# A change to a kernel

A Trainium2 kernel in raw Bass. Each change is traced through the code before it is run; then its result is given, and at the end why.

## The inputs

From the reference program:

~~~python
D_MODEL = 1024
BATCH = 1
SEQ = 256
DEPTH = 1
DEC_BATCH = 8
DEC_SEQ = 1
PAST_LEN = 2048
PAGE_SIZE = 128
SSD_HEADS = 16
SSD_HEADDIM = 64
SSD_D = SSD_HEADS * SSD_HEADDIM
SSD_GROUPS = 2
D_STATE = 128
CONV_W = 4
CONV_DIM = SSD_D + 2 * SSD_GROUPS * D_STATE
SSD_CHUNK = 64
HG_HEADS = 8
HG_DK = 128
HG_DV = 128
HG_D = HG_HEADS * HG_DV
HG_CHUNK = 32
D_MIX = SSD_D + HG_D
IN_SPLITS = (SSD_D, CONV_DIM, SSD_HEADS, HG_HEADS * HG_DK, HG_HEADS * HG_DK, HG_D, HG_D)
IN_COLS = sum(IN_SPLITS)
N_EGROUPS = 4
EXPERTS_PER_GROUP = 4
N_EXPERTS = N_EGROUPS * EXPERTS_PER_GROUP
EXPERT_FF = 512
TOP_K = 2
PLE_DIM = 256
EPS = 1e-6
kernel_name = 'hybrid_ssd_hgrn2_hmoe_decode_step'
~~~

The reference program's inputs, by name, type and shape:

~~~text
x_prompt: float32 [1, 256, 1024]
x_sample: float32 [8, 1, 1024]
state_ssm: float32 [1, 8, 16, 64, 128]
state_conv: float32 [1, 8, 3, 1536]
state_hgrn: float32 [1, 8, 8, 128, 128]
p_prompt: float32 [1, 1, 256, 256]
p_sample: float32 [1, 8, 1, 256]
norm_mix_w: float32 [1, 1024]
w_in: float32 [1, 1024, 6672]
conv_w: float32 [1, 4, 1536]
conv_b: float32 [1, 1536]
dt_bias: float32 [1, 16]
a_log: float32 [1, 16]
d_skip: float32 [1, 16]
ssd_norm_w: float32 [1, 1024]
lb_logits: float32 [2, 1024]
hg_norm_w: float32 [1, 1024]
w_out: float32 [1, 2048, 1024]
norm_ffn_w: float32 [1, 1024]
w_router_group: float32 [1, 1024, 4]
b_router_group: float32 [1, 4]
w_router_expert: float32 [1, 1024, 16]
b_router_expert: float32 [1, 4, 4]
w_exp_gate: float32 [1, 16, 1024, 512]
w_exp_up: float32 [1, 16, 1024, 512]
w_exp_down: float32 [1, 16, 512, 1024]
norm_ple_w: float32 [1, 1024]
w_ple_gate: float32 [1, 1024, 1024]
w_ple_proj: float32 [1, 256, 1024]
final_norm_w: float32 [1024]
~~~

## The kernel

This version passes the check below. Parts that the changes do not touch are left out, as marked.

~~~python
from contextlib import ExitStack
import concourse.bass as bass
import numpy as np
from concourse import mybir
ALU = mybir.AluOpType
ACT = mybir.ActivationFunctionType
AX = mybir.AxisListType
F32 = mybir.dt.float32
BF16 = mybir.dt.bfloat16
P = 128
D = 1024
NP_, NS = 256, 8
T = NP_ + NS
# ... lines 14 to 31 left out
PLE = 256
EPS = 1e-6
ARENA = 43400
TOK = [(0, 128), (128, 128), (256, 8)]
BIG = 1e30
C_Z, C_X, C_DT, C_Q = 0, SD, SD + CONV, SD + CONV + H
# ... lines 38 to 45 stand in the diff
LATE_ORDER = [k + 4 * half for k in range(4) for half in range(2)]
K_ID, K_CAUSAL, K_ONES, K_AFTER, K_LM, K_W4 = 0, 128, 256, 512, 640, 640 + 1024
K_IOTA = K_W4 + 4
K_TOK = K_IOTA + 384
K_EPS = K_TOK + 3
K_HALF = K_EPS + 1
K_N = K_HALF + 1
# ... lines 53 to 55 left out
def constants():
    i = np.arange(P)
    row, col = i[:, None], i[None, :]
    c = np.zeros((P, K_N), np.float32)
    c[:, K_ID:K_ID + P] = row == col
    c[:, K_CAUSAL:K_CAUSAL + P] = row <= col
    c[:, K_ONES:K_ONES + P] = 1.0
    c[:, K_ONES + P:K_ONES + 2 * P] = row <= col
    c[:, K_AFTER:K_AFTER + P] = row > col
    r, q = row % BLK, np.arange(BLK)[None, :]
    for a in range(NL - 1):
# ... lines 67 to 72 stand in the diff
    c[:, K_EPS] = EPS
    c[:, K_HALF] = i >= CAP
    return np.concatenate([c, np.zeros((P, ZEROS), np.float32)], axis=1)
class JobList:
    def __init__(self):
        self.at = {}
    def add(self, *name):
        self.at[name] = len(self.at)
    def __getitem__(self, name):
        return self.at[name if isinstance(name, tuple) else (name,)]
class PackedSems:
    def __init__(self, sem, k):
# ... lines 85 to 91 left out
        self.rows, self.sent = pair("rows"), pair("sent")
class ExpertSems:
    def __init__(self, sem, k):
# ... lines 95 to 102 left out
        self.rows, self.sent = pair("rows"), pair("sent")
def make_jobs():
# ... lines 105 to 122 left out
    for tt in range(2):
# ... lines 124 to 131 left out
            a.add("diff", q, part)
    for i in range(2):
        a.add("st", i)
    for tt in range(2):
        for half in range(2):
            a.add("vtok", tt, half)
# ... lines 138 to 145 stand in the diff
        if h == Y_NORM_AT:
            for g in range(G):
                a.add("yn", g)
        a.add("proj", P_Z + 2 * h)
        if h:
            for name in ("klt", "o", "sth"):
# ... lines 152 to 164 left out
    for tt in range(3):
# ... lines 166 to 176 left out
    for tt in range(3):
# ... lines 178 to 180 left out
def build(nc, ins, outs, consts):
# ... lines 182 to 196 left out
    with ctx:
        def sb(name, shape):
            return ctx.enter_context(nc.sbuf_tensor(name, shape, F32))
        def sem(name):
            return ctx.enter_context(nc.semaphore(name))
        K = sb("K", [P, K_N])
        ident = K[:, K_ID:K_ID + P]
        ones = K[:, K_ONES:K_ONES + P]
        eps = K[:, K_EPS:K_EPS + 1]
# ... lines 206 to 212 left out
        def carve(*shape, at=None):
            if at is not None:
                used[0] = at
            n = int(np.prod(shape))
            v = arena[:, used[0]:used[0] + n]
            used[0] += n
            assert used[0] <= ARENA, used[0]
            if len(shape) == 1:
                return v
            names = "abcd"[:len(shape)]
            return v.rearrange(f"p ({' '.join(names)}) -> p {' '.join(names)}",
                               **{c: s for c, s in zip(names, shape)})
# ... lines 225 to 229 left out
        vtok = carve(2, D)
# ... lines 231 to 243 left out
        xtok = carve(3, D, at=temp)
# ... lines 245 to 249 left out
        AM = carve(2, H, P, at=P_Z * T)
        bc23 = carve(2, 2 * G * N, at=(P_V + 4) * T)
        BCb = [bc01[:, 0], bc01[:, 1], bc23[:, 0], bc23[:, 1]]
        rows_a = vtok[:, :, :].rearrange("p a b -> p (a b)")
        tail, bcs = rows_a[:, 0:CONV], rows_a[0:NS, CONV:CONV + 2 * G * N]
        EMq = [EM, rows_a[:, 0:4 * 384].rearrange("p (h l) -> p h l", h=4)]
        QK = [carve(2, 8, NP_, at=decode)]
        R = carve(2, NP_)
        L = carve(2, NP_)
# ... lines 259 to 265 stand in the diff
        orow = carve(2 * DV)
        assert used[0] <= decode
        KL = [carve(2, NP_, at=KT * T), carve(2, NP_)]
        assert used[0] <= P_Q * T
        stage_h = carve(HH, DV, at=early)
        vb = carve(2, HH * DV)
# ... lines 272 to 276 left out
        GU = [carve(2, 4096, at=ring), carve(2, 4096, at=ring + 3 * 4096), W]
        DN = [carve(4096, at=ring + 2 * 4096), carve(4096, at=NPROJ * T - 4096), carve(4096, at=0)]
        def over_weights(p, k):
            return GU[p][:, k] if k < 2 else DN[p]
        htok = carve(3, D, at=4096)
# ... lines 282 to 300 left out
        o_xg = carve(2, D, at=NPROJ * T)
# ... lines 302 to 306 left out
        o_actT = carve(2, 4, P, at=0)
        o_OH = carve(OH_SLOTS * 3 * P // 2).bitcast(BF16).rearrange("p (u t s) -> p u t s", u=OH_SLOTS, t=3)
        assert used[0] <= 4096
        pairs = carve(3, 2, D, at=ring + 3 * 4096)
        pair_hot = carve(2, T, at=NPROJ * T + 8192 + 3 * E * RV)
        late_hot = sq_all[:, 4 * T:5 * T]
        assert used[0] <= ring
        gs = carve(2, T, at=0)
        fT = carve(KT, T, at=4096)
        WP = GU[2]
        wpp = carve(2, D, at=4096)
# ... lines 318 to 320 left out
        ple_in = ([K[:, K_AFTER + T * c:K_AFTER + T * (c + 1)] for c in range(4)] +
                  [sq_all[:, T * c:T * (c + 1)] for c in range(4)])
        ostage = carve(3, D, at=ring)
# ... lines 324 to 366 left out
        row_of = ctx.enter_context(nc.sbuf_tensor("rows", [P, 2, 3 * E], mybir.dt.uint32))
        first_at = ctx.enter_context(nc.sbuf_tensor("first_at", [P, 1], mybir.dt.uint32))
# ... lines 369 to 371 left out
        bank = [ctx.enter_context(nc.psum_tensor(f"bank{i}", [P, 512], F32)) for i in range(8)]
        a_full, a_took = sem("a_full"), sem("a_took")
        v_full, v_took = sem("v_full"), sem("v_took")
# ... lines 375 to 395 left out
        s1_new, s1_out = sem("s1_new"), [sem(f"s1_out{i}") for i in range(4)]
        xds_ready = sem("xds_ready")
        u1_ready, u1_used = sem("u1_ready"), sem("u1_used")
        store = sem("store")
        hg_sig, hg_fk = sem("hg_sig"), sem("hg_fk")
        drow_ready = sem("drow_ready")
# ... lines 402 to 408 stand in the diff
        s2_new, s2_out = sem("s2_new"), [sem("s2_out0"), sem("s2_out1")]
        u2_ready = sem("u2_ready")
        y_raw, gate_silu, sq_m, sd_m, mixed = (sem("y_raw"), sem("gate_silu"), sem("sq_m"), sem("sd_m"),
                                               sem("mixed"))
        r_in, r_exp = sem("r_in"), sem("r_exp")
        hrow_out = sem("hrow_out")
# ... lines 415 to 429 left out
        def _(eng):
            eng.dma_start(K[:, :], consts[:, 0:K_N]).then_inc(ld_k, 16)
            for i, (t0, n) in enumerate(TOK):
# ... lines 433 to 437 left out
            for g, c in enumerate(starts):
                if g >= 2:
                    eng.wait_ge(a_full, ja["proj", 4 * g - 5] + 1)
                eng.dma_start(W[:, g % 2].rearrange("p (k c) -> p k c", k=KT), w_in[:, :, c:c + 512]
                              ).then_inc(w_slot[g % 2], 16)
            def w_out_group(g):
                if g < 2:
                    eng.wait_ge(a_full, ja["proj", 4 * (11 + g) + 3] + 1)
                else:
                    eng.wait_ge(v_full, jv["mix", 2 * (g - 2) + 1] + 1)
# ... lines 448 to 451 left out
            def weights(m, t, ex, h, p, first):
                for k, (name, slot, full, used_by) in enumerate((
# ... lines 454 to 484 left out
            eng.wait_ge(v_full, jv["os", HH - 1] + 1)
# ... lines 486 to 489 left out
            eng.wait_ge(v_full, jv["ot"] + 1)
# ... lines 491 to 497 left out
            eng.wait_ge(v_full, jv["mix", 5] + 1)
            load_up(2)
            eng.wait_ge(v_full, jv["mix", KT - 1] + 1)
            load_gate(2)
            eng.wait_ge(hrow_out, 48)
            eng.wait_ge(main.rows[0], 16)
            load_down(2)
            ple_weights(ld_pp)
            def load_pairs():
# ... lines 507 to 509 left out
                for k in range(TOP_K):
                    r = pair_rows[k * T:(k + 1) * T]
                    eng.dma_start(pairs[:, 0:2, k], r[0:NP_].rearrange("(t p) d -> p t d", p=P)).then_inc(pair_in, 16)
                    eng.dma_start(pairs[0:NS, 2, k], r[NP_:T]).then_inc(pair_in, 16)
# ... lines 514 to 543 left out
            for tt, (t0, n) in enumerate(TOK):
                if tt == 1:
                    eng.wait_ge(v_took, jv["out", tt, 1] + 1)
# ... lines 547 to 552 left out
        def _(eng):
# ... lines 554 to 556 left out
            eng.dma_start(dtb, ins["dt_bias"][0:1].to_broadcast([P, H])).then_inc(ld_s, 16)
            eng.dma_start(alog, ins["a_log"][0:1].to_broadcast([P, H])).then_inc(ld_s, 16)
            eng.dma_start(wr[:, :, 0:4], ins["w_router_group"][0].rearrange("(k p) c -> p k c", p=P)).then_inc(ld_r, 16)
            eng.dma_start(wr[:, :, 4:20], ins["w_router_expert"][0].rearrange("(k p) c -> p k c", p=P)).then_inc(ld_r, 16)
            eng.dma_start(rb[:, 0:4], ins["b_router_group"][0:1].to_broadcast([P, 4])).then_inc(ld_r, 16)
# ... lines 562 to 572 left out
            def bc_load(b):
                eng.dma_start(BCb[b % 4], bc_rows[b:b + 1].to_broadcast([P, 2 * G * N])).then_inc(bcb_in[b % 4], 16)
            for b in range(4):
                s1_load(b)
            eng.wait_ge(v_took, jv["bcs"] + 1)
# ... lines 578 to 597 left out
            def vb_load(b):
                eng.dma_start(vb[:, b % 2], v_rows[b:b + 1].to_broadcast([P, HH * DV])).then_inc(vb_in[b % 2], 16)
# ... lines 600 to 614 left out
            for b in range(NS):
                s2_store(b)
                if b + 2 < NS:
                    vb_load(b + 2)
                    eng.wait_ge(v_full, jv["os", b] + 1)
# ... lines 620 to 630 left out
            eng.wait_ge(v_full, jv["mix", KT - 1] + 1)
            for p in range(2):
                eng.memset(xg[:, p], 0.0).then_inc(xg_clear, 1)
            def gather(m, t, base):
# ... lines 635 to 637 left out
                eng.indirect_dma_start(
                    out=o_xg[:, p], out_offset=None, in_=h_rows,
                    in_offset=bass.IndirectOffsetOnAxis(ap=row_of[:, 0, base + t:base + t + 1], axis=0),
                    bounds_check=T - 1, oob_is_err=False).then_inc(m.rows[p], 16)
# ... lines 642 to 654 left out
            def gather_halves(t):
# ... lines 656 to 658 left out
                at = row_of[:, 0, t:t + 1] if t else first_at[:, 0:1]
                eng.indirect_dma_start(
                    out=xg[:, p], out_offset=None, in_=h_halves,
                    in_offset=bass.IndirectOffsetOnAxis(ap=at, axis=0),
                    bounds_check=2 * T - 1, oob_is_err=False).then_inc(main.rows[p], 16)
# ... lines 664 to 682 left out
            eng.wait_ge(v_took, jv["idx"] + 1)
# ... lines 684 to 698 left out
        def _(eng):
# ... lines 700 to 707 left out
            def open_v(*name):
                n = jv[name]
                if n >= 4:
                    eng.wait_ge(v_took, n - 3)
                return bank[4 + n % 4]
            def norm_part(k, c):
# ... lines 714 to 716 left out
                if c == KT - 1:
                    last.then_inc(a_full, 1)
            eng.wait_ge(ld_k, 16)
            for ft in range(KT):
                ps = open_a("xT", ft)
                for i, (t0, n) in enumerate(TOK):
# ... lines 723 to 725 left out
                last.then_inc(a_full, 1)
            eng.wait_ge(ld_prm, 16 * 9)
            nc.tensor.transpose(open_v("prm")[:, 0:R_N], prow[0:R_N], ident[0:R_N, 0:R_N]).then_inc(v_full, 1)
            for ft in range(KT):
                norm_part(0, ft)
            def proj_tile(slot, j, first, n_bank, very_first=False):
# ... lines 732 to 738 left out
                last.then_inc(a_full, 1)
# ... lines 740 to 746 left out
            nc.tensor.transpose(open_v("prmD")[:, 0:KT], drow[0:KT], ident[0:KT, 0:KT]).then_inc(v_full, 1)
            ps = open_v("cst")
# ... lines 749 to 751 left out
            last.then_inc(v_full, 1)
# ... lines 753 to 755 left out
            ps = open_v("dt")
            for i, (t0, n) in enumerate(TOK):
                for k in range(KT):
                    last = mm(ps[0:n, H * i:H * i + H], hT[:, k, t0:t0 + n], wdt[:, k], start=(k == 0), stop=(k == KT - 1))
            last.then_inc(v_full, 1)
            proj_group(3)
            eng.wait_ge(silu_done, CT)
            ps = open_v("bcs")
            for j in range(4):
                last = nc.tensor.transpose(ps[0:NS, j * P:(j + 1) * P], CV[:, KT + j, NP_:T], ident)
            last.then_inc(v_full, 1)
            for g in range(G):
                ps = open_v("cb", g)
                mm(ps[:, 0:NP_], CV[:, KT + g, 0:P], CV[:, KT + G + g, 0:NP_], start=True, stop=True)
                mm(ps[:, NP_:384], CV[:, KT + g, P:NP_], CV[:, KT + G + g, P:NP_], start=True, stop=True
                   ).then_inc(v_full, 1)
            eng.wait_ge(dtx_ready, 2)
            ps = open_v("dts")
            for k, src in enumerate((dtx, eax)):
# ... lines 775 to 777 left out
            last.then_inc(v_full, 1)
# ... lines 779 to 783 left out
            last.then_inc(a_full, 1)
            ps = open_a("w")
            eng.wait_ge(dt_ready, 1)
            after = K[:, K_AFTER:K_AFTER + P]
# ... lines 788 to 790 left out
            mm(ps[:, 2 * H:3 * H], after, av[:, 0], start=True, stop=True).then_inc(a_full, 1)
            for i in range(3):
                ps = open_a("tail", i)
                for j in range(4):
                    last = nc.tensor.transpose(ps[0:11, j * P:(j + 1) * P], PR[:, 4 * i + j, NP_ - 3:T], ident)
                last.then_inc(a_full, 1)
            for tt in range(2):
                for half in range(2):
                    ps = open_v("xs", tt, half)
# ... lines 800 to 802 left out
                    last.then_inc(v_full, 1)
# ... lines 804 to 810 left out
            def diff(q):
                heads = slice(4 * q, 4 * q + 4)
                eng.wait_ge(am_ready, 2)
                for part, (w, tile) in enumerate(((after, 0), (after, 1), (ones, 1))):
                    ps = open_a("diff", q, part)
                    mm(ps[:, :].rearrange("p (h l) -> p h l", h=4), w, AM[:, tile, heads], start=True, stop=True
                       ).then_inc(a_full, 1)
            def y_pair(f):
                ps = open_v("y", f)
                eng.wait_ge(m_ready, 2 * f + 2)
                pair = [(slice(HD * i, HD * i + HD), slice(HD * (2 * f + i), HD * (2 * f + i) + HD),
                         EMq[f // 2 % 2][:, (2 * f + i) % 4]) for i in range(2)]
                for r, c, m in pair:
                    mm(ps[r, 0:NP_], xdt[:, 0, c], m[:, 0:NP_], start=True, stop=False, skip_group_check=True)
                for r, c, m in pair:
                    last = mm(ps[r, P:NP_], xdt[:, 1, c], m[:, NP_:384], start=False, stop=True, skip_group_check=True)
                last.then_inc(v_full, 1)
# ... lines 828 to 833 left out
            for i in range(2):
# ... lines 835 to 840 left out
                last.then_inc(a_full, 1)
            for tt in range(2):
                for half in range(2):
                    ps = open_a("vtok", tt, half)
# ... lines 845 to 847 left out
                    last.then_inc(a_full, 1)
            for f in range(KT - 2, KT):
                y_pair(f)
            for half in range(2):
                ps = open_a("vs", half)
                for j in range(4):
                    last = nc.tensor.transpose(ps[0:NS, j * P:(j + 1) * P], PR[:, P_V + 4 * half + j, NP_:T], ident)
                last.then_inc(a_full, 1)
# ... lines 856 to 873 stand in the diff
                for half in range(2):
                    eng.wait_ge(s2_new, HH * b + 4 * half + 4)
                    for i in range(4):
                        h = 4 * half + i
                        last = mm(ps[32 * i:32 * i + NS, DV * half:DV * half + DV], Qz[:, h, b], S2[:, b % 2, h],
                                  start=True, stop=True)
                last.then_inc(v_full, 1)
            def decode_turn():
                ps = open_v("ot")
                eng.wait_ge(v_took, jv["os", HH - 1] + 1)
                for half in range(2):
                    last = nc.tensor.transpose(ps[:, DV * half:DV * half + DV], orow[:, DV * half:DV * half + DV], ident)
                last.then_inc(v_full, 1)
            def head_out(h):
                hl = h % 2
                hc = slice(h * P, (h + 1) * P)
                ps = open_a("klt", h)
                eng.wait_ge(kl_ready, h // 2 + 1)
                for tt in range(2):
                    last = nc.tensor.transpose(ps[:, tt * P:(tt + 1) * P], KL[h // 2 % 2][:, hl, tt * P:(tt + 1) * P], ident)
# ... lines 894 to 899 stand in the diff
                ps = open_a("sth", h)
                eng.wait_ge(a_took, ja["klt", h] + 1)
                for tt in range(2):
                    last = mm(ps[:, 0:DV], klt[:, hl, tt], vtok[:, tt, hc], start=(tt == 0), stop=(tt == 1))
                last.then_inc(a_full, 1)
            for h in range(HH):
                levels(h)
                if h:
                    decode_out(h - 1)
                if h == Y_NORM_AT:
                    for g in range(G):
# ... lines 911 to 914 left out
                        last.then_inc(a_full, 1)
# ... lines 916 to 926 left out
            def mix(c, ks):
                g = c // 2
                s = (13 + g) % 2
                if 0 in ks:
# ... lines 931 to 933 left out
                    ps = open_v("mix", c)
# ... lines 935 to 941 left out
                if 15 in ks:
                    last.then_inc(v_full, 1)
# ... lines 944 to 947 left out
            for h in range(HH):
                ps = open_a("on", h)
                eng.wait_ge(sq_m, 2 + h // 4)
                mm(ps[:, 0:T], ones, osq[:, h], start=True, stop=True).then_inc(a_full, 1)
# ... lines 952 to 955 left out
            def router_part(k):
                ps = open_v("rlog") if k == 0 else bank[4 + jv["rlog"] % 4]
                eng.wait_ge(norm_done, KT + k + 1)
                last = mm(ps[0:20, 0:T], wr[:, k], hT[:, k], start=(k == 0), stop=(k == KT - 1))
                if k == KT - 1:
                    last.then_inc(v_full, 1)
            def turn_factors(ps, col):
                for i, (t0, n) in enumerate(TOK):
                    last = nc.tensor.transpose(ps[0:n, col + i:col + i + 1], rstd[0:1, 1, t0:t0 + n], ident[0:1, 0:1])
# ... lines 965 to 975 left out
            mm(ps[:, 0:T], ones, sq[:, 0], start=True, stop=True).then_inc(a_full, 1)
            def h_row(i, half):
# ... lines 978 to 981 left out
                last.then_inc(a_full, 1)
            for half in range(2):
                h_row(0, half)
            ps = open_v("rt")
            eng.wait_ge(v_took, jv["rlog"] + 1)
            for i, (t0, n) in enumerate(TOK):
                nc.tensor.transpose(ps[0:n, 20 * i:20 * i + 20], rstd[0:20, 0, t0:t0 + n], ident[0:20, 0:20])
            eng.wait_ge(a_took, ja["norm", 1] + 1)
            turn_factors(ps, 60).then_inc(v_full, 1)
# ... lines 991 to 993 left out
            def keep_busy(ps, times):
                for _ in range(times):
                    mm(ps[:, :], ident, K[:, 0:512], start=True, stop=True)
            eng.wait_ge(counting_ready, 1)
            eng.wait_ge(mt_ready, 2)
            ps = open_v("cnt")
            up_to, every = counting[:, 0:P], counting[:, P:2 * P]
            mm(ps[:, 0:4 * E], up_to, Mt[:, :, :], start=True, stop=False, skip_group_check=True)
            for i in range(3):
                last = mm(ps[:, E * (i + 1):4 * E].rearrange("p (t e) -> p t e", e=E), every,
                          Mt[:, i:i + 1].to_broadcast([P, 3 - i, E]), start=False, stop=(i == 2), skip_group_check=True)
            last.then_inc(v_full, 1)
            halves = [slice(CAP * c, CAP * c + CAP) for c in range(2)]
            ps = open_v("idx")
# ... lines 1008 to 1013 left out
            last.then_inc(v_full, 1)
            def table(name, first, turns):
                ps = open_v("tab", name)
# ... lines 1017 to 1022 left out
                last.then_inc(v_full, 1)
# ... lines 1024 to 1041 left out
            def turn_rows(m, t, h, p):
                eng.wait_ge(m.rows[p], h * 16 + 16)
# ... lines 1044 to 1122 left out
            def halves_rows(t):
                p = t % 2
                eng.wait_ge(main.rows[p], t // 2 * 16 + 16)
# ... lines 1126 to 1129 left out
            def halves_act(t):
# ... lines 1131 to 1134 left out
                else:
                    eng.wait_ge(v_took, jv["tab", 1] + 1)
# ... lines 1137 to 1230 left out
            for c in range(KT):
# ... lines 1232 to 1237 left out
                last.then_inc(v_full, 1)
# ... lines 1239 to 1252 left out
            for half in range(2):
                out_row(open_a("out", 0, half), 0, half).then_inc(a_full, 1)
            ps = open_v("sd")
            eng.wait_ge(a_took, ja["norm", 3] + 1)
            turn_factors(ps, 0).then_inc(v_full, 1)
            for half in range(2):
                out_row(open_v("out", 1, half), 1, half).then_inc(v_full, 1)
            for half in range(2):
                out_row(open_a("out", 2, half), 2, half).then_inc(a_full, 1)
        @block.scalar
        def _(eng):
            activation = nc.scalar.activation
            def full(*name):
                n = ja[name]
                eng.wait_ge(a_full, n + 1)
                return bank[n % 4]
            for r, name, rows in ((R_CW, "conv_w", 48), (R_CB, "conv_b", 12), (R_SN, "ssd_norm_w", 8),
# ... lines 1270 to 1274 left out
                eng.dma_start(prow[r:r + rows], src).then_inc(ld_prm, 16)
# ... lines 1276 to 1320 left out
            eng.wait_ge(v_full, jv["dts"] + 1)
# ... lines 1322 to 1341 left out
            for q in range(H // 4):
                if q == 1:
                    eng.wait_ge(tail_out, 32)
                if q >= 2:
                    eng.wait_ge(v_full, jv["y", 2 * (q - 2) + 1] + 1)
                em = EMq[q % 2]
                for part in range(3):
                    ps = full("diff", q, part)[:, :].rearrange("p (h l) -> p h l", h=4)
                    if part < 2:
                        activation(em[:, :, NP_ * part:NP_ * part + P], ps, ACT.Exp).then_inc(a_took, 1)
# ... lines 1352 to 1358 left out
            eng.wait_ge(v_full, jv["y", KT - 1] + 1)
# ... lines 1360 to 1364 left out
            eng.wait_ge(v_took, jv["y", KT - 1] + 1)
            for half in range(2):
                activation(vss[:, 512 * half:512 * half + 512], full("vs", half)[0:NS, :], ACT.Copy).then_inc(a_took, 1)
            def decode_kv(b):
                eng.wait_ge(vb_in[b % 2], 16 * (b // 2 + 1))
                for h in range(HH):
                    x = vb[:, b % 2, h * DV:(h + 1) * DV]
                    activation(x, x, ACT.Copy, scale=KK[:, h, NP_ + b:NP_ + b + 1]).then_inc(u2_ready, 1)
            def head_take(h):
                hl = h % 2
                if h == 0:
                    eng.wait_ge(st_out, 16)
                activation(klt[:, hl].rearrange("p a b -> p (a b)"), full("klt", h)[:, 0:NP_], ACT.Copy).then_inc(a_took, 1)
                activation(PR[:, P_F + h, 0:NP_], full("o", h)[:, 0:NP_], ACT.Copy).then_inc(a_took, 1)
# ... lines 1379 to 1399 left out
            eng.wait_ge(v_took, jv["ot"] + 1)
# ... lines 1401 to 1487 left out
            for c in range(KT):
                eng.wait_ge(v_took, jv["pg", c] + 1)
# ... lines 1490 to 1496 left out
            eng.wait_ge(v_took, jv["sd"] + 1)
# ... lines 1498 to 1503 left out
        def _(eng):
# ... lines 1505 to 1509 left out
            def full(*name):
                n = jv[name]
                eng.wait_ge(v_full, n + 1)
                return bank[4 + n % 4]
            def took(*name):
                eng.wait_ge(v_took, jv[name] + 1)
            def tt(out, a, b, op=ALU.mult):
                return nc.vector.tensor_tensor(out, a, b, op)
# ... lines 1518 to 1523 left out
            def col(r):
                return prm[:, r:r + 1]
            def spread(x, n):
                rows = x.shape[0]
                return x.rearrange("p (h o) -> p h o", o=1).to_broadcast([rows, x.shape[1], n])
            def weighted(c, job, row):
                took(job, c)
                ts(hT[:, c], xT[:, c], col(row + c), ALU.mult).then_inc(norm_done, 1)
# ... lines 1532 to 1534 left out
            def norm(k, row):
                eng.wait_ge(a_took, ja["norm", k] + 1)
                link(nc.vector.reciprocal(rstd[:, 0], rstd[:, 1]))
                for ft in range(KT):
                    stt(hT[:, ft], xT[:, ft], col(row + ft), rstd[:, 0], ALU.mult, ALU.mult).then_inc(norm_done, 1)
            nc.vector.tensor_copy(prm[:, 0:R_N], full("prm")[:, 0:R_N]).then_inc(v_took, 1)
# ... lines 1541 to 1549 left out
            nc.vector.tensor_copy(prm[:, R_N:R_N + KT], full("prmD")[:, 0:KT]).then_inc(v_took, 1)
            nc.vector.tensor_copy(convu.rearrange("p c b k -> p (c b k)"), full("cst")[:, 0:288]).then_inc(v_took, 1)
# ... lines 1552 to 1557 left out
            for c in range(CT):
                eng.wait_ge(a_took, ja["proj", c] + 1)
                raw, out = PR[:, c], CV[:, c]
                link(ts(out, raw, col(R_CW + 3 * CT + c), ALU.mult, col(R_CB + c), ALU.add))
                old = convu[:, c].rearrange("p b k -> p k b")
                for k in range(3):
                    s = 3 - k
                    stt(out[:, s:NP_], raw[:, 0:NP_ - s], col(R_CW + k * CT + c), out[:, s:NP_], ALU.mult, ALU.add)
                    last = stt(out[:, NP_:T], old[:, k], col(R_CW + k * CT + c), out[:, NP_:T], ALU.mult, ALU.add)
# ... lines 1567 to 1571 left out
            link(tt(dtr[:, 0:2], ps[:, 0:2 * H].rearrange("p (t h) -> p t h", h=H),
                    dtb.rearrange("p (o h) -> p o h", o=1).to_broadcast([P, 2, H]), ALU.add))
            tt(dtr[0:NS, 2], ps[0:NS, 2 * H:3 * H], dtb[0:NS], ALU.add).then_inc(v_took, 1)
# ... lines 1575 to 1588 left out
            stt(av, dtv, -1.0, aneg.rearrange("p (o h) -> p o h", o=1).to_broadcast([P, 3, H]),
# ... lines 1590 to 1594 left out
            causal = K[:, K_CAUSAL:K_CAUSAL + P].rearrange("p (o s) -> p o s", o=1).to_broadcast([P, H, P])
            nc.vector.tensor_copy(bcs, full("bcs")[0:NS, :]).then_inc(v_took, 1)
            for g in range(G):
                tt(CBm[:, g], full("cb", g)[:, 0:384], K[:, K_CAUSAL:K_CAUSAL + 384]).then_inc(v_took, 1)
            ps = full("dts")
            link(nc.vector.tensor_copy(DX, ps[:, 0:64].rearrange("p (f b) -> p b f", f=KT)))
            nc.vector.tensor_copy(EX, ps[:, 64:128].rearrange("p (f b) -> p b f", f=KT)).then_inc(v_took, 1)
            took("dts")
            tt(xds, CV[:, 0:KT, NP_:T].rearrange("p f b -> p b f"), DX).then_inc(xds_ready, 1)
            for i in range(2):
                for half in range(2):
                    tt(xdt[:, i, 512 * half:512 * half + 512].rearrange("p (h q) -> p h q", q=HD),
                       full("xs", i, half)[:, :].rearrange("p (h q) -> p h q", q=HD),
                       spread(dtv[:, i, 8 * half:8 * half + 8], HD)).then_inc(v_took, 1)
# ... lines 1609 to 1629 left out
            link(tt(DX, CV[:, 0:KT, NP_:T].rearrange("p f b -> p b f"),
                    prm[:, R_N:R_N + KT].rearrange("p (o f) -> p o f", o=1).to_broadcast([P, NS, KT])))
            eng.wait_ge(a_took, ja["tail", 2] + 1)
            link(tt(PR[:, 0:KT, NP_:T].rearrange("p f b -> p b f"), yss, DX, ALU.add))
# ... lines 1634 to 1643 left out
            def last_of(x, s):
                return x[:, :, :, s - 1:s].to_broadcast([P, 2, NP_ // (2 * s), s])
            def tree(pair, first=0, stop=8):
                h = slice(2 * pair, 2 * pair + 2)
                f2 = PR[:, P_F + 2 * pair:P_F + 2 * pair + 2, 0:NP_]
                q2 = PR[:, P_Q + 2 * pair:P_Q + 2 * pair + 2, 0:NP_]
                k2 = KK[:, h, 0:NP_]
                qk = QK[pair % 2]
                if pair >= 2 and first == 0:
                    eng.wait_ge(v_full, jv["off", 2 * pair - 3] + 1)
# ... lines 1654 to 1656 left out
                for a in range(first, stop):
# ... lines 1658 to 1662 left out
                    ol, orr = halves(qk[:, :, a], s)
# ... lines 1664 to 1673 left out
                if stop == 8:
                    if pair >= 2:
                        eng.wait_ge(a_full, ja["klt", 2 * pair - 3] + 1)
# ... lines 1677 to 1685 left out
            def y_take(f):
                stt(PR[:, f, 0:NP_], CV[:, f, 0:NP_], col(R_N + f), full("y", f)[:, 0:NP_], ALU.mult, ALU.add
                    ).then_inc(v_took, 1)
            for h in range(H):
                eng.wait_ge(a_took, ja["diff", h // 4, 2] + 1)
                em = EMq[h // 4 % 2][:, h % 4]
                tt(em, em, CBm[:, h // 8]).then_inc(m_ready, 1)
                if h % 2 and h >= 5:
                    y_take(h // 2 - 2)
            for f in range(KT - 2, KT):
                y_take(f)
# ... lines 1697 to 1726 stand in the diff
                    took("os", b - 1)
                    tt(orow, orow, ps, ALU.add).then_inc(v_took, 1)
                else:
                    nc.vector.tensor_copy(orow, ps).then_inc(v_took, 1)
# ... lines 1731 to 1747 stand in the diff
                for k in range(HH):
                    eng.wait_ge(u2_ready, h * HH + k + 1)
                    st = S2[:, h % 2, k]
                    stt(st, st, PR[:, P_F + k, NP_ + h:NP_ + h + 1], vb[:, h % 2, k * DV:(k + 1) * DV],
                        ALU.mult, ALU.add).then_inc(s2_new, 1)
                if h < HH - 2:
# ... lines 1754 to 1757 left out
                if h == HH - 1:
                    eng.wait_ge(sd_m, 1)
                    eng.wait_ge(y_raw, 1)
                    for f in range(KT):
                        stt(y[:, f], y[:, f], col(R_SN + f), rstd[:, f // 4], ALU.mult, ALU.mult).then_inc(mixed, 1)
            take_decoded(HH - 1)
            nc.vector.tensor_copy(o[:, :, NP_:T].rearrange("p (a i) b -> p a i b", a=2),
                                  full("ot")[:, 0:2 * DV].rearrange("p (a i r) -> p a i r", a=2, i=4)[:, :, :, 0:NS]
                                  ).then_inc(v_took, 1)
            for h in range(HH):
# ... lines 1768 to 1770 left out
                last = stt(o[:, h], o[:, h], col(R_HN + h), PR[:, P_G + h], ALU.mult, ALU.mult)
# ... lines 1772 to 1779 left out
            nc.vector.tensor_copy(rv[:, :, :, 0], K[:, K_TOK:K_TOK + 1].rearrange("p (o c) -> p o c", o=1)
                                  .to_broadcast([P, 3, E]))
            for i, (t0, n) in enumerate(TOK):
# ... lines 1783 to 1785 left out
                ts(places[:, i, 0:1], K[:, K_TOK:K_TOK + 1], 2.0, ALU.mult)
            nc.vector.tensor_copy(counting, K[:, K_CAUSAL:K_CAUSAL + 2 * P]).then_inc(counting_ready, 1)
# ... lines 1788 to 1792 left out
            for c in range(KT):
                tt(xT[:, c], xT[:, c], full("mix", c)[:, 0:T], ALU.add).then_inc(v_took, 1)
# ... lines 1795 to 1800 left out
            def bc(x, n=4):
                return x.rearrange("p (t o) -> p t o", o=1).to_broadcast([P, 3, n])
            def red(out, x, op):
                link(nc.vector.tensor_reduce(out, x, AX.X, op))
# ... lines 1805 to 1809 left out
            def top(out, x, op):
                return nc.vector.tensor_reduce(out, x, AX.X, op)
            def of_group(x):
                return x.rearrange("p t (g o) -> p t g o", o=1).to_broadcast([P, 3, EG, EPG])
            w4 = K[:, K_W4:K_W4 + 4].rearrange("p (o e) -> p o e", o=1).to_broadcast([P, 3, 4])
            link(nc.vector.memset(Mt[:, :, :], 0.0))
            nc.vector.tensor_copy(rstd[0:20, 0], full("rlog")[0:20, 0:T]).then_inc(v_took, 1)
# ... lines 1817 to 1820 left out
            ts(rt[0:NS, 2], ps[0:NS, 40:60], rtok[0:NS, 0, 2:3], ALU.mult).then_inc(v_took, 1)
            took("rt")
            w16 = K[:, K_W4:K_W4 + 4].rearrange("p (o g e) -> p o g e", o=1, g=1).to_broadcast([P, 3, EG, EPG])
            lg, ex = rt[:, :, 0:4], rt[:, :, 4:20].rearrange("p t (g e) -> p t g e", g=EG)
            rbg = rb[:, 0:4].rearrange("p (o e) -> p o e", o=1).to_broadcast([P, 3, 4])
            rbe = rb[:, 4:20].rearrange("p (o g e) -> p o g e", o=1, g=EG).to_broadcast([P, 3, EG, EPG])
# ... lines 1827 to 1829 left out
            ohb = ohg.rearrange("p t (g o) -> p t g o", o=1).to_broadcast([P, 3, EG, EPG])
# ... lines 1831 to 1848 left out
            def one_hots(start, stop):
                for t in range(start, stop):
                    tt(OH[:, t], K[:, K_IOTA:K_IOTA + CAP].rearrange("p (o s) -> p o s", o=1).to_broadcast([P, 3, CAP]),
                       slot1[:, :, t:t + 1].to_broadcast([P, 3, CAP]), ALU.is_equal).then_inc(oh_ready, 1)
# ... lines 1853 to 1856 left out
            nc.vector.tensor_reduce(most[:, :], ps[:, 3 * E:4 * E], AX.X, ALU.max).then_inc(v_took, 1)
            took("cnt")
            one_hots(1, TAB0)
            ts(first_at[:, :], full("idx")[:, 0:1], AWAY, ALU.add, K[:, K_HALF:K_HALF + 1], ALU.add).then_inc(v_took, 1)
# ... lines 1861 to 1878 left out
            link(tt(g4, ohb, rs[:, 10].rearrange("p t (o e) -> p t o e", o=1).to_broadcast([P, 3, EG, EPG])))
            ts(rv[:, :, :, 2].rearrange("p t (g e) -> p t g e", g=EG),
               rs[:, 15].rearrange("p t (o e) -> p t o e", o=1).to_broadcast([P, 3, EG, EPG]), float(T), ALU.mult)
# ... lines 1882 to 1886 left out
            def over_one_hots():
                for t in range(2 * E):
                    if t >= OH_SLOTS:
                        eng.wait_ge(o_oh_used, t - OH_SLOTS + 1)
                    tt(o_OH[:, t % OH_SLOTS], iota_over(t), slot1[:, :, t % E:t % E + 1].to_broadcast([P, 3, P]), ALU.is_equal
# ... lines 1892 to 1911 left out
            tables(full("tab", 0), TAB0, 0).then_inc(v_took, 1)
# ... lines 1913 to 1962 left out
            def late_rows():
                at = late_at
                link(ts(at, tabf[:, SENT:E, 0], K[:, K_HALF:K_HALF + 1], ALU.subtract, 0.5, ALU.mult))
                ts(late_hot, K[:, K_IOTA:K_IOTA + T], -1.0, ALU.add, at[:, 0:1], ALU.is_equal).then_inc(late_ready, 1)
# ... lines 1967 to 1977 left out
            def weigh(n):
                eng.wait_ge(sum_took, 2 * KT + n + 1)
                ts(hT[:, n], xT[:, n], col(R_PLE + n), ALU.mult).then_inc(norm_done, 1)
            eng.wait_ge(tab_ready, 1)
            halves_mul(0)
            tables(full("tab", 1), E - TAB0, TAB0).then_inc(v_took, 1)
# ... lines 1984 to 2024 left out
            def gate_in(c):
                tt(gs[:, c % 2], full("pg", c)[:, 0:T], rstd[:, 0]).then_inc(v_took, 1)
            def add_ple(c):
# ... lines 2028 to 2031 left out
                ts(fT[:, c], xT[:, c], col(R_FIN + c), ALU.mult).then_inc(norm_done, 1)
# ... lines 2033 to 2037 left out
            token_factors(1, full("sd")).then_inc(v_took, 1)
            took("sd")
            for half in range(2):
                ts(ostage[:, 1, 512 * half:512 * half + 512], full("out", 1, half)[:, :], rtok[:, 1, 1:2], ALU.mult
                   ).then_inc(v_took, 1)
# ... lines 2043 to 2063 left out
~~~

## The check

Each version is built for the chip and then run in the instruction-level simulator with its race detector on. The run must end, and the outputs must be finite and agree with the reference within bounds. A version can fail by a data race, a semaphore race, a deadlock, NaN or inf, wrong values, a read of memory that it has not written, or a refusal by the build. The simulator fills memory that was never written with NaN and refuses most reads of bytes that still belong to an earlier tile. The race detector takes semaphore waits and drains, with what follows from them, as order. Queue order serves between TensorE's matmuls and transposes, except in the row-tile case below; on another engine it does not order a compute instruction's write after an earlier compute instruction's read, whatever the distance. It also counts as data races, when nothing orders them, two engines on one PSUM bank and 32-partition quadrant, reads included; two matmuls from different row tiles of one tiling mode into one bank and quadrant; and two Pool instructions in which different Q7 cores both read or both write the same 16 partitions, the cores being counted from each operand's start partition. A wait on an engine's compute instruction covers its earlier compute instructions. Most reads of SBUF or PSUM bytes last written under another tensor's name are refused, padding included.

## Change 1, to the kernel above

~~~diff
--- before.py
+++ after.py
@@ -38,8 +38,9 @@
 P_X, P_Q, P_F, P_V, P_Z, P_G = 0, 12, 20, 28, 36, 44
 NPROJ = 52
 Y_NORM_AT = 6
-BLK = P // 2
-NL = 7
+BLK = P // 4
+NL = 6
+K_BM = 640 + NL * BLK
 TAB0 = 4
 OH_SLOTS = 8
 RV = 8
@@ -67,6 +68,7 @@
         x = r ^ q
         c[:, K_LM + a * BLK:K_LM + (a + 1) * BLK] = (x >= 2 ** a) & (x < 2 ** (a + 1)) & (r < q)
     c[:, K_LM + (NL - 1) * BLK:K_LM + NL * BLK] = r == q
+    c[:, K_BM:K_BM + P] = row // BLK == col // BLK
     c[:, K_W4:K_W4 + 4] = [4, 3, 2, 1]
     c[:, K_IOTA:K_IOTA + 3 * P] = np.arange(1, 3 * P + 1)
     c[:, K_TOK:K_TOK + 3] = row + P * np.arange(3)
@@ -138,8 +140,7 @@
     for half in range(2):
         a.add("vs", half)
     for h in range(HH):
-        for tt in range(2):
-            v.add("lv", h, tt)
+        v.add("lv", h)
         v.add("off", h)
         if h:
             v.add("os", h - 1)
@@ -259,7 +260,8 @@
         S2 = carve(2, HH, DV, at=decode + 5120)
         assert used[0] <= ARENA
         QK.append(carve(2, 8, NP_, at=temp))
-        LVt = carve(2, NL, BLK)
+        LVt = carve(2, 2, NL, BLK)
+        strip = carve(2, 2, BLK)
         AT = carve(2, 384)
         klt = carve(2, 2, P)
         Qz = carve(HH, NS, NS)
@@ -402,7 +404,7 @@
         mixers_done = sem("mixers_done")
         lb_exp, lb_in = sem("lb_exp"), sem("lb_in")
         qk_ready, kl_ready = sem("qk_ready"), sem("kl_ready")
-        lv_masked, at_sum, at_moved = sem("lv_masked"), sem("at_sum"), sem("at_moved")
+        lv_masked, at_sum, at_spread, at_moved = sem("lv_masked"), sem("at_sum"), sem("at_spread"), sem("at_moved")
         qz_ready = sem("qz_ready")
         vs_out, vb_in = sem("vs_out"), [sem("vb_in0"), sem("vb_in1")]
         s2_in = [sem("s2_in0"), sem("s2_in1")]
@@ -856,18 +858,28 @@
             def levels(h):
                 qk, hl = QK[h // 2 % 2], h % 2
                 eng.wait_ge(qk_ready, 16 * (h // 2 + 1))
+                ps = open_v("lv", h)
                 for tt in range(2):
-                    ps = open_v("lv", h, tt)
-                    blocks = [slice(tt * P + BLK * i, tt * P + BLK * i + BLK) for i in range(2)]
+                    blocks = [slice(tt * P + BLK * r, tt * P + BLK * r + BLK) for r in range(4)]
                     for a in range(NL):
-                        for i, tk in enumerate(blocks):
+                        c = BLK * (NL * tt + a)
+                        for r, tk in enumerate(blocks):
                             x = qk[:, hl, a, tk] if a < NL - 1 else KK[:, h, tk]
                             y = qk[:, hl, a, tk] if a < NL - 1 else PR[:, P_Q + h, tk]
-                            mm(ps[BLK * i:BLK * i + BLK, BLK * a:BLK * a + BLK], x, y, start=True, stop=True)
-                    mm(ps[0:BLK, BLK * NL:BLK * NL + BLK], qk[:, hl, NL - 1, blocks[0]], qk[:, hl, NL - 1, blocks[1]],
-                       start=True, stop=True).then_inc(v_full, 1)
+                            mm(ps[BLK * r:BLK * r + BLK, c:c + BLK], x, y, start=True, stop=True)
+                for tt in range(2):
+                    c = BLK * (2 * NL + tt)
+                    for i in range(2):
+                        k0 = tt * P + 2 * BLK * i
+                        last = mm(ps[2 * BLK * i:2 * BLK * i + 2 * BLK, c:c + BLK], qk[:, hl, 5, k0:k0 + 2 * BLK],
+                                  qk[:, hl, 5, k0 + BLK:k0 + 2 * BLK], start=True, stop=True)
+                last.then_inc(v_full, 1)
                 ps = open_v("off", h)
-                mm(ps[:, 0:P], qk[:, hl, 7, 0:P], qk[:, hl, 7, P:NP_], start=True, stop=True).then_inc(v_full, 1)
+                mm(ps[:, 0:P], qk[:, hl, 7, 0:P], qk[:, hl, 7, P:NP_], start=True, stop=True)
+                for tt in range(2):
+                    last = mm(ps[:, P + 64 * tt:P + 64 * tt + 64], qk[:, hl, 6, tt * P:tt * P + P],
+                              qk[:, hl, 6, tt * P + 64:tt * P + P], start=True, stop=True)
+                last.then_inc(v_full, 1)
             def decode_out(b):
                 ps = open_v("os", b)
                 eng.wait_ge(qz_ready, 2)
@@ -894,6 +906,7 @@
                 last.then_inc(a_full, 1)
                 ps = open_a("o", h)
                 eng.wait_ge(v_took, jv["off", h] + 1)
+                eng.wait_ge(at_moved, 2 * h + 2)
                 mm(ps[:, 0:NP_], vtok[:, 0, hc], AT[:, hl, 0:NP_], start=True, stop=False, skip_group_check=True)
                 mm(ps[:, P:NP_], vtok[:, 1, hc], AT[:, hl, NP_:384], start=False, stop=True, skip_group_check=True
                    ).then_inc(a_full, 1)
@@ -1697,30 +1710,44 @@
             eng.wait_ge(a_full, ja["st", 1] + 1)
             eng.wait_ge(st_out, 16)
             eng.wait_ge(hg_fk, 2 * HH)
-            nc.vector.memset(AT[BLK:P, :, 0:BLK], 0.0)
-            nc.vector.memset(AT[BLK:P, :, NP_:NP_ + BLK], 0.0)
             nc.vector.memset(Qz[:, :, :, :], 0.0).then_inc(qz_ready, 1)
             eng.wait_ge(qz_ready, 1)
             nc.vector.tensor_copy(Qz.rearrange("p h b c -> p h (b c)")[:, :, 0:NS * NS:NS + 1], PR[:, P_Q:P_Q + HH, NP_:T]
                                   ).then_inc(qz_ready, 1)
-            def mask(h, i):
-                if h:
-                    eng.wait_ge(at_sum, 2 * h + i - 1)
-                tt(LVt[:, i].rearrange("p a b -> p (a b)"), full("lv", h, i)[:, 0:NL * BLK], K[:, K_LM:K_LM + NL * BLK]
+            def mask(h):
+                if h >= 2:
+                    eng.wait_ge(at_sum, h - 1)
+                tt(LVt[:, h % 2].rearrange("p t a b -> p t (a b)"),
+                   full("lv", h)[:, 0:2 * NL * BLK].rearrange("p (t c) -> p t c", t=2),
+                   K[:, K_LM:K_LM + NL * BLK].rearrange("p (o c) -> p o c", o=1).to_broadcast([P, 2, NL * BLK])
                    ).then_inc(lv_masked, 1)
-            def own_block(h, i):
-                return AT[:, h % 2, NP_ * i:NP_ * i + P]
-            def level_sum(h, i):
-                eng.wait_ge(lv_masked, 2 * h + i + 1)
-                nc.vector.tensor_reduce(own_block(h, i)[:, BLK:P], LVt[:, i].rearrange("p a c -> p c a"), AX.X, ALU.add
+            def own_blocks(h):
+                return AT[:, h % 2].rearrange("p (t c) -> p t c", c=P)[:, 0:3:2]
+            def level_sum(h):
+                eng.wait_ge(lv_masked, h + 1)
+                nc.vector.tensor_reduce(strip[:, h % 2], LVt[:, h % 2].rearrange("p t a c -> p t c a"), AX.X, ALU.add
                                         ).then_inc(at_sum, 1)
-            def first_block(h, i):
-                eng.wait_ge(at_sum, 2 * h + i + 1)
-                nc.vector.tensor_copy(own_block(h, i)[0:BLK, 0:BLK], own_block(h, i)[0:BLK, BLK:P]).then_inc(at_moved, 1)
-            def between(h, i):
-                eng.wait_ge(at_moved, 2 * h + i + 1)
-                nc.vector.tensor_copy(own_block(h, i)[0:BLK, BLK:P], full("lv", h, i)[0:BLK, NL * BLK:NL * BLK + BLK]
-                                      ).then_inc(v_took, 1)
+            def on_diagonal(h):
+                eng.wait_ge(at_sum, h + 1)
+                tt(own_blocks(h).rearrange("p t (b c) -> p t b c", b=4),
+                   strip[:, h % 2].rearrange("p t (o c) -> p t o c", o=1).to_broadcast([P, 2, 4, BLK]),
+                   K[:, K_BM:K_BM + P].rearrange("p (o b c) -> p o b c", o=1, b=4).to_broadcast([P, 2, 4, BLK])
+                   ).then_inc(at_spread, 1)
+            def fifth_level(h):
+                eng.wait_ge(at_spread, h + 1)
+                c = 2 * NL * BLK
+                for i in range(2):
+                    rows = slice(2 * BLK * i, 2 * BLK * i + BLK)
+                    last = nc.vector.tensor_copy(own_blocks(h)[rows, :, 2 * BLK * i + BLK:2 * BLK * i + 2 * BLK],
+                                                 full("lv", h)[rows, c:c + 2 * BLK].rearrange("p (t c) -> p t c", t=2))
+                    if i == 0:
+                        last.then_inc(at_moved, 1)
+                last.then_inc(v_took, 1)
+            def last_levels(h):
+                ps = full("off", h)
+                nc.vector.tensor_copy(own_blocks(h)[0:64, :, 64:P], ps[0:64, P:2 * P].rearrange("p (t c) -> p t c", t=2)
+                                      ).then_inc(at_moved, 1)
+                nc.vector.tensor_copy(AT[:, h % 2, P:2 * P], ps[:, 0:P]).then_inc(v_took, 1)
             def take_decoded(b):
                 ps = full("os", b)[:, 0:2 * DV]
                 if b:
@@ -1731,17 +1758,13 @@
             y = PR[:, 0:KT]
             o = PR[:, P_F:P_F + HH]
             for h in range(HH):
-                for i in range(2):
-                    mask(h, i)
+                mask(h)
                 if h >= 2:
                     eng.wait_ge(a_full, ja["o", h - 2] + 1)
-                for i in range(2):
-                    level_sum(h, i)
-                for i in range(2):
-                    first_block(h, i)
-                for i in range(2):
-                    between(h, i)
-                nc.vector.tensor_copy(AT[:, h % 2, P:2 * P], full("off", h)[:, 0:P]).then_inc(v_took, 1)
+                level_sum(h)
+                on_diagonal(h)
+                fifth_level(h)
+                last_levels(h)
                 if h:
                     take_decoded(h - 1)
                 eng.wait_ge(s2_in[h % 2], 16 * (h // 2 + 1))
~~~

### Trace

1. Hunks in order.
- Constants: `BLK` 64→32, `NL` 7→6, new `K_BM = 640 + NL * BLK`.
- `constants()`: fills 128 columns at `K_BM`.
- Jobs: two `("lv", h, tt)` become one `("lv", h)`.
- Arena: `LVt` becomes `carve(2, 2, NL, BLK)`; new `strip`.
- Semaphores: new `at_spread`.
- PE `levels`: 32-wide column tiles, a level-5 pair, level 6 moved into the "off" bank.
- PE `head_out`: extra wait on `at_moved`.
- Vector: AT memsets removed; `mask`, `level_sum`, `on_diagonal`, `fifth_level`, `last_levels` replace the old helpers, and the head loop calls them.

2. Constants. `K_LM` now covers 640..831 (6·32 = 192). `K_BM` = 832, ending at 960, below `K_W4` = 1664. Masks a = 0..4 cover x in [1, 32) with r = row % 32, and columns 160..191 hold identity, so a 32×32 block is complete. `K_BM` arrives with `eng.dma_start(K[:, :], consts[:, 0:K_N])`. Later `ple_in` places data over K from 512 to 1568, including `K_BM`. The wait of that overlay is in left-out lines, but it already had to protect `K_LM` up to 1088, read by the same Vector head loop. The printed order puts `ple_weights(ld_pp)` after `jv["mix", KT - 1]`, `hrow_out` and other waits, well past the heads. No overlap appears.

3. Arena. Old `LVt`: 2·7·64 = 896 words. New: 2·2·6·32 = 768, plus `strip` 2·2·32 = 128, total 896. `AT`, `klt` and `Qz` keep their addresses. `strip` lies in what was the tail of `LVt`, first written after the same `st`, `st_out` and `hg_fk` waits. Space and first-writer order are unchanged.

4. PE columns of the lv bank. c = 32·(6·tt + a): tt=0 uses 0..191, tt=1 uses 192..383. Level 5 uses c = 384 + 32·tt, ending at 448 ≤ 512. Each diagonal matmul has K=128, M=32, N=32, at partitions 0, 32, 64, 96. Is start 96 allowed? The Trainium skill on TensorE lists 0/32/64/96 as column positions, and `decode_out` has `ps[32 * i:32 * i + NS]` with i up to 3. Level 5 uses M=64 at 0 and 64. Every matmul contracts over 128 partitions, so there is one row tile only, and the different-row-tile collision cannot arise.

5. Written bits. Every lv and off matmul is `start=True, stop=True`. The Trainium skill's PSUM page says that the first flag clears bits over bank × quadrant, not data. Nothing accumulates here, so earlier columns survive. The off bank takes columns 0:128 for level 7, then 128:192 and 192:256 for level 6. All columns read later are written: lv 0..383 on all 128 partitions, lv 384..447 on partitions 0..127, off 0..255 on all.

6. Which levels carry which pairs? The old code used level 6 as keys of the first 64 against queries of the second 64, level 7 for 128, and mask a for `r ^ q` in [2^a, 2^(a+1)). Hence level 5 joins 32-blocks within 64: keys `k0:k0+64` (only the first 32 used), queries `k0+32:k0+64`. Level 6 uses keys tt·128.., queries tt·128+64... These match. The unused rows of the level-5 product are finite and never copied.

7. Mask and reduction. `LVt[:, h%2]` as [128, 2, 192] multiplies PSUM [128, 2, 192] and `K_LM` broadcast over t. The reduction views [128, 2, 32, 6] and writes [128, 2, 32] in fp32. One PSUM input, three free dims at most; dims of this rank already occur in `tt(g4, ohb, ...)`. Legal.

8. Placement. `AT[:, h % 2]` splits to [128, 3, 128]; `0:3:2` picks columns 0..127 and 256..383. Does the stepped slice count two? The kept `0:NS * NS:NS + 1` (0:64:9) has to yield 8 for its copy, so the count rounds up. `on_diagonal` writes strip[p, t, c]·BM[p, 32b+c] over [128, 2, 4, 32]: the value at the own block, zero elsewhere. All 256 own-block columns are thus written for every head, replacing the removed memsets. Both SBUF inputs start at partition 0, so the different-quadrant hang does not apply.

9. `fifth_level`: i=0 writes rows 0:32, columns 32:64; i=1 writes rows 64:96, columns 96:128, from lv 384:448 viewed as [32, 2, 32]. `last_levels`: rows 0:64, columns 64:128 from off 128:256; then columns 128:256 from off 0:128. These regions are mutually disjoint, and each overlays only the zeros of `on_diagonal`. Rows 64:128 × columns 0:64 stay zero. The causal matrix is right.

10. Same-engine hazards on Vector, where queue order is not enough.
- mask→sum: `lv_masked, h + 1`.
- sum→spread: `at_sum, h + 1`.
- spread→copies: `at_spread, h + 1`, preceding both `fifth_level` and `last_levels`.
- `LVt` reuse: mask(2) waits `at_sum` ≥ 1, which is level_sum(0); mask(7) waits 6, which is level_sum(5).
- `strip` reuse: level_sum(2) overwrites what on_diagonal(0) read; fifth_level(0) already waited `at_spread` ≥ 1. Head 7 follows the wait for 6 in head 5.
- `AT` reuse: `a_full` of o(h-2) precedes on_diagonal(h); that matmul itself waited for `v_took` of off(h-2), so reads and old writes are both ordered.

11. Counters. Per head `v_took` gains one from fifth_level's second copy, one from last_levels, and one from take_decoded(h-1): lv, off, os, matching the job order. `v_full` gains one each for lv and off. Both lv reads (mask and level-5 copies) precede the lv `v_took`, and a wait on that covers the earlier reads, so the bank cannot be reopened early. `at_moved` gains two per head, so PE's `2 * h + 2` is 2 for h=0, 8 for h=3, 16 for h=7, all from one engine in sequence. The other two AT copies, the second level-5 copy and the final off copy, are covered by `v_took` of off(h). No increment ambiguity exists.

12. Could three jobs per head deadlock? Order: lv0, off0, lv1, off1, os0, lv2, off2, os1... Four back from lv(h) is os(h-3); from off(h), lv(h-1); from os(h-1), off(h-1). Vector finishes off(h-1) needing only lv(h-1), off(h-1) and o(h-3), all issued earlier by PE. Previously os(h-1) needed os(h-2) taken, which is later than off(h-1), so the constraint is looser. `head_out` of a head needs only its off job, which needs nothing later. The call position of `head_out` is left out and unchanged. No cycle.

13. QK reuse: `tree` waits `jv["off", 2 * pair - 3]`; the off increment sits on the last level-6 matmul, after all reads of that qk, and matmuls complete in program order by the TensorE page. Left-out uses of `BLK`, `NL` or `("lv", h, i)` cannot be seen; nothing printed shows one.

14. Weighing: no fault was found. The riskiest new access is `on_diagonal` writing whole own blocks, overlaid by PSUM copies; it is closed by `eng.wait_ge(at_spread, h + 1)` and the `a_full` wait on o(h-2). Forecast: the version runs to the end with correct values.

Verdict before the run: it passes the check (chance of passing: 90 in 100).

### Result

The version passed the check. It also gave the right result on a Trainium2 chip.

## Why change 1 passed

A near version failed with a data race:

~~~text
PsumBankConflict: PSUM bank conflict (core 0): PE WRITE(bank2) and the earlier PE WRITE(bank2) both use PSUM bank 2, partitions 0-31, and nothing orders them: the earlier instruction is PE instruction #648 and engine PE is only synchronized with PE instructions through #565. PSUM collision: two Tensor Engine matmuls from different row tiles (stationary operands at SBUF partitions 0 and 32, tiling mode 32x128) write the same PSUM bank quadrant (partitions 0-127 and 0-127) without ordering. The PE array runs different row tiles of one tiling mode concurrently; on trn2 this is NRT error 1004 (PSUM_COLLISION) at 4 or more fp32 columns per matmul and silently wrong sums at 1-2 columns.
[cut]
~~~

From that version to this one (the hunks that bear on the fault; 5 others are left out):

~~~diff
--- before.py
+++ after.py
@@ -905,20 +907,8 @@
                 ps = open_a("o", h)
                 eng.wait_ge(v_took, jv["off", h] + 1)
-                eng.wait_ge(at_sum, h + 1)
-                at = AT[:, hl]
-                mm(ps[:, P:NP_], vtok[:, 0, hc], at[:, A_OFF:A_OFF + P], start=True, stop=False, skip_group_check=True)
-                for tt in range(2):
-                    for r in range(4):
-                        rows, c = slice(BLK * r, BLK * r + BLK), tt * P + BLK * r
-                        mm(ps[:, c:c + BLK], vtok[rows, tt, hc], at[rows, BLK * tt:BLK * tt + BLK], start=(tt == 0),
-                           stop=False, skip_group_check=True)
-                    for i in range(2):
-                        rows, c = slice(2 * BLK * i, 2 * BLK * i + BLK), tt * P + 2 * BLK * i + BLK
-                        mm(ps[:, c:c + BLK], vtok[rows, tt, hc], at[rows, A_5 + BLK * tt:A_5 + BLK * tt + BLK],
-                           start=False, stop=False, skip_group_check=True)
-                    c = tt * P + 64
-                    last = mm(ps[:, c:c + 64], vtok[0:64, tt, hc], at[0:64, A_6 + 64 * tt:A_6 + 64 * tt + 64], start=False,
-                              stop=True, skip_group_check=True)
-                last.then_inc(a_full, 1)
+                eng.wait_ge(at_moved, 2 * h + 2)
+                mm(ps[:, 0:NP_], vtok[:, 0, hc], AT[:, hl, 0:NP_], start=True, stop=False, skip_group_check=True)
+                mm(ps[:, P:NP_], vtok[:, 1, hc], AT[:, hl, NP_:384], start=False, stop=True, skip_group_check=True
+                   ).then_inc(a_full, 1)
                 ps = open_a("sth", h)
                 eng.wait_ge(a_took, ja["klt", h] + 1)
@@ -1732,13 +1722,31 @@
                    K[:, K_LM:K_LM + NL * BLK].rearrange("p (o c) -> p o c", o=1).to_broadcast([P, 2, NL * BLK])
                    ).then_inc(lv_masked, 1)
+            def own_blocks(h):
+                return AT[:, h % 2].rearrange("p (t c) -> p t c", c=P)[:, 0:3:2]
             def level_sum(h):
                 eng.wait_ge(lv_masked, h + 1)
-                nc.vector.tensor_reduce(AT[:, h % 2, 0:2 * BLK].rearrange("p (t c) -> p t c", t=2),
-                                        LVt[:, h % 2].rearrange("p t a c -> p t c a"), AX.X, ALU.add).then_inc(at_sum, 1)
+                nc.vector.tensor_reduce(strip[:, h % 2], LVt[:, h % 2].rearrange("p t a c -> p t c a"), AX.X, ALU.add
+                                        ).then_inc(at_sum, 1)
+            def on_diagonal(h):
+                eng.wait_ge(at_sum, h + 1)
+                tt(own_blocks(h).rearrange("p t (b c) -> p t b c", b=4),
+                   strip[:, h % 2].rearrange("p t (o c) -> p t o c", o=1).to_broadcast([P, 2, 4, BLK]),
+                   K[:, K_BM:K_BM + P].rearrange("p (o b c) -> p o b c", o=1, b=4).to_broadcast([P, 2, 4, BLK])
+                   ).then_inc(at_spread, 1)
             def fifth_level(h):
+                eng.wait_ge(at_spread, h + 1)
                 c = 2 * NL * BLK
-                nc.vector.tensor_copy(AT[:, h % 2, A_5:A_5 + 2 * BLK], full("lv", h)[:, c:c + 2 * BLK]).then_inc(v_took, 1)
+                for i in range(2):
+                    rows = slice(2 * BLK * i, 2 * BLK * i + BLK)
+                    last = nc.vector.tensor_copy(own_blocks(h)[rows, :, 2 * BLK * i + BLK:2 * BLK * i + 2 * BLK],
+                                                 full("lv", h)[rows, c:c + 2 * BLK].rearrange("p (t c) -> p t c", t=2))
+                    if i == 0:
+                        last.then_inc(at_moved, 1)
+                last.then_inc(v_took, 1)
             def last_levels(h):
-                nc.vector.tensor_copy(AT[:, h % 2, A_OFF:A_OFF + NP_], full("off", h)[:, 0:NP_]).then_inc(v_took, 1)
+                ps = full("off", h)
+                nc.vector.tensor_copy(own_blocks(h)[0:64, :, 64:P], ps[0:64, P:2 * P].rearrange("p (t c) -> p t c", t=2)
+                                      ).then_inc(at_moved, 1)
+                nc.vector.tensor_copy(AT[:, h % 2, P:2 * P], ps[:, 0:P]).then_inc(v_took, 1)
             def take_decoded(b):
                 ps = full("os", b)[:, 0:2 * DV]
~~~

The easiest place to break was how a compact 32-wide diagonal reaches the "o" matmuls. The near version multiplied the strips directly, `vtok[rows, tt, hc]` by `at[rows, ...]` with `rows` of 32 partitions, all into one bank. Its message names stationary operands at SBUF partitions 0 and 32, mode 32x128, on bank 2. The likely pair is the r=0 and r=1 matmuls of one tile.

The deciding rule is in the message and on the Trainium skill's PSUM page: different row tiles of one tiling mode may not write one bank and quadrant unordered. Queue order does not serve there.

This version contracts over all 128 partitions: `mm(ps[:, 0:NP_], vtok[:, 0, hc], AT[:, hl, 0:NP_], ...)` and its partner. That works because `on_diagonal` multiplies the strip by the `K_BM` mask, writing every off-block element as zero, before the level copies overlay their rectangles. `at_spread` orders those copies. `at_moved` and the `v_took` of off(h) order the matmuls. In `levels` too every operand spans 128 partitions, so only column tiles differ.

The near version's `start=(tt == 0)` pieces would also clear the bits of sums already open in that bank. This version has only one starting matmul per "o" bank.

The trace in hindsight. The forecast was right. Steps 8 to 11 decided it: whole own blocks are written with zeros, overlaid by disjoint rectangles, and ordered by `at_spread`, `at_moved` and `v_took`. Step 4 named the very rule the near version broke and closed it for `levels`; the trace did not apply it to the "o" matmuls, whose printed operands also span 128 partitions.

Step 12 is false in "needing only lv(h-1), off(h-1) and o(h-3)": the in-order Vector queue also passes os(h-3) and head h-2's `s2_in` and `u2_ready` waits first. Its "needs only its off job" is too narrow as well: `head_out` also waits for `kl_ready` and for the `a_took` of klt(h). No cycle follows.

Step 9 is false in "each overlays only the zeros of `on_diagonal`" for the last copy: `on_diagonal` never writes AT columns 128:256, which that copy fills whole. The regions are still disjoint, and its conclusion holds.

Steps 2, 12 and 13 leaned partly on left-out lines. The pass settles the `0:3:2` count, the K overlay timing, the absence of a deadlock and unseen uses of `BLK`.

To carry over. When a block-diagonal operand is stored compactly, check whether the matmuls that consume it slice the contraction to 32 or 64 partitions and write one PSUM bank; spreading it over zeros to a full 128-partition contraction avoids the row-tile collision.
